# A change to a kernel

A Trainium2 kernel in raw Bass. Each change is traced through the code before it is run; then its result is given, and at the end why.

## The inputs

From the reference program:

~~~python
D_MODEL = 1024
BATCH = 1
SEQ = 256
DEPTH = 1
N_META = 16
A_HEADS = 4
A_DK = 64
A_DV = 2 * A_DK
B_HEADS = 4
B_DQ = 128
B_DC = 256
B_DV = 128
IDX_HEADS = 8
IDX_DIM = 64
IDX_TOPK_MAX = 256
REL_BUCKETS = 32
REL_MAX_DIST = 128
N_BIAS_HEADS = A_HEADS + B_HEADS
D_FF = 2816
Q_BLOCK = 128
EPS = 1e-6
A_SCALE = A_DK ** -0.5
B_SCALE = B_DC ** -0.5
IN_SIZES = (
    A_HEADS * 2 * A_DK,
    A_HEADS * 2 * A_DK,
    A_HEADS * A_DV,
    B_HEADS * B_DQ,
    B_DC,
    IDX_HEADS * IDX_DIM,
    IDX_DIM,
    IDX_HEADS,
)
N_IN = sum(IN_SIZES)
IN_SPLITS = [int(v) for v in np.cumsum(IN_SIZES)[:-1]]
D_MIX = A_HEADS * A_DV + B_HEADS * B_DV
DEPTH_2 = 2
CHUNK = 64
A_HEADS_2 = 8
A_NOPE = 64
A_ROPE = 32
A_VDIM = 64
A_QLORA = 256
A_KVLORA = 128
ROPE_THETA = 10000.0
B_DIM = 64
POOL_WINDOWS = (2, 4, 8, 16)
POOL_CH = 64
A_WIDTH = A_HEADS_2 * A_VDIM
B_WIDTH = B_HEADS * B_DIM
C_WIDTH = len(POOL_WINDOWS) * POOL_CH
D_MIX_2 = A_WIDTH + B_WIDTH + C_WIDTH
N_GROUPS = 4
def setup_inputs(seed=0):
    out = dict(first_inputs(seed))
    for name, value in second_inputs(seed + 1).items():
        if name != "x":
            out[name + "_2"] = value
    return out
def setup_inputs(seed=0):
    import zlib
    import numpy as np
    out = dict(_drawn_inputs(seed))
    spreads = {}
    factors = {'b_kv_norm': 6.527,
     'b_q_norm': 4.509,
     'ffn2_norm': 2.79,
     'norm1_g_2': 3.168,
     'q_norm_g_2': 5.958,
     'kv_norm_g_2': 3.924,
     'pool_scale_2': 3.251,
     'b_group_2': 23.12,
     'b_expert_2': 23.821,
     'final_g_2': 7.846,
     'a_q_norm': 3.691,
     'a_k_norm': 3.504,
     'a_subln': 3.77,
     'norm2_g_2': 6.884}
    for name, (base, spread) in spreads.items():
        noise = np.random.default_rng([zlib.crc32(name.encode()), seed]).standard_normal(out[name].shape)
        drawn = base * np.exp(spread * noise) if base else spread * noise
        out[name] = __import__('jax').numpy.asarray(drawn.astype(out[name].dtype))
    for name, factor in factors.items():
        out[name] = (out[name] * factor).astype(out[name].dtype)
    return out
~~~

## The kernel

This version passes the check below. Parts that the changes do not touch are left out, as marked.

~~~python
from contextlib import ExitStack
import math
import numpy as np
import concourse.bass as bass
from concourse import mybir
F32 = mybir.dt.float32
F32R = mybir.dt.float32r
I32 = mybir.dt.int32
BF16 = mybir.dt.bfloat16
ALU = mybir.AluOpType
ACT = mybir.ActivationFunctionType
AX_X = mybir.AxisListType.X
P = 128
D = 1024
KT = D // P
NMETA, SEQ = 16, 256
T1 = NMETA + SEQ
T2 = SEQ
D_FF = 2816
FT = D_FF // P
FC = FT // 2
CH = KT * 256
AH, ADK, ADV = 4, 64, 128
BH, BDC = 4, 256
IH, TOPK = 8, 64
TOKENS1 = [(0, 128), (128, 128), (256, T1 - 256)]
BLOCKS1 = [(NMETA, 128), (NMETA + 128, 128)]
BLOCKS2 = [(0, 128), (128, 128)]
MH = 8
SH = 4
# ... lines 31 to 38 left out
EPS = 1e-6
LAM0 = 0.8 - 0.6 * math.exp(0.0)
GX = 384
ROW = 512
# ... lines 43 to 46 left out
G_AQ, G_AK, G_BKV, G_BQ, G_SUB = 64, 65, 66, 68, 70
G_QN, G_KVN, G_PS = 71, 75, 77
G_LAM = 81
# ... lines 50 to 57 stand in the diff
C_COS = C_NM + 384
# ... lines 59 to 61 left out
C_BE = C_IO + CAP
# ... lines 63 to 68 stand in the diff
    return ap.broadcast_to(shape)
def constants():
    c = np.zeros((P, C_ALL), np.float32)
# ... lines 72 to 78 stand in the diff
    c[:64, C_M2 + 192:C_M2 + 256] = NEG
    q = np.arange(T2)
    c[:, C_NM:C_NM + T2] = np.where(p[:, None] < q[None, :], 0.0, NEG)
    c[:, C_NM + T2:C_NM + 384] = np.where(p[:, None] < p[None, :], 0.0, NEG)
    inv = (np.float32(10000.0) ** (-np.arange(0, 32, 2, dtype=np.float32) / np.float32(32))).astype(np.float32)
    ang = np.arange(T2, dtype=np.float32)[:, None] * inv[None, :]
    cos, sin = np.cos(ang).T, np.sin(ang).T
    cos2, sin2 = np.concatenate([cos, cos]), np.concatenate([-sin, sin])
    s = 96.0 ** -0.5
    for j, t in enumerate((cos2 * s, sin2 * s, cos2, sin2)):
        c[64:96, C_COS + j * T2:C_COS + (j + 1) * T2] = t
    for g, w in enumerate((2, 4, 8, 16)):
        r = slice(64 * (g % 2), 64 * (g % 2) + 64)
        c[r, C_IC + (g // 2) * T2:C_IC + (g // 2 + 1) * T2] = 1.0 / np.minimum(q + 1.0, w)
    c[:, C_FO:C_FO + 32] = 32 - np.arange(32)
    n = 383 - np.arange(ROW)
    nf = np.maximum(n, 1).astype(np.float32)
    large = 16 + (np.log(nf / np.float32(16)) / np.float32(math.log(8)) * np.float32(16)).astype(np.int32)
    bucket = np.where(np.maximum(n, 0) < 16, np.maximum(n, 0), np.minimum(large, 31))
    b = np.zeros((32, 2 * ROW), np.float32)
    b[:, C_OH:C_OH + ROW] = np.arange(32)[:, None] == bucket[None, :]
# ... lines 100 to 107 stand in the diff
            if name not in sems:
                sems[name] = ctx.enter_context(nc.semaphore(name))
            return sems[name]
        def sb(name, shape, dt=F32):
# ... lines 112 to 114 left out
        xn = sb("xn", [P, KT, T1])
        sq = sb("sq", [P, 10, T1])
        root = sb("root", [P, 2, T1])
        rstd = sb("rstd", [P, 2, T1])
        mixT = sb("mixT", [P, KT, T1])
        G = sb("G", [P, 8, GX])
        cst = sb("cst", [P, C_ALL])
        gn = sb("gn", [P, G_ALL])
        w_uk = sb("w_uk", [P, 4, 256])
        w_uv = sb("w_uv", [P, 4, 2, P])
# ... lines 125 to 151 left out
        at = {}
# ... lines 153 to 167 left out
        uT = carve("uT", 0, 18, T1)
        va = carve("va", at["uT"], 3, 512)
        ikT = carve("ikT", at["va"], T1)
        iw = carve("iw", at["ikT"], 3, IH)
        qlT = carve("qlT", at["iw"], 8, T1)
# ... lines 173 to 178 stand in the diff
        aT = carve("aT", at["a_sb"], 2, 384)
        gb = carve("gb", at["aT"], 2, 272)
        score = carve("score", W0, 272)
        rel = carve("rel", W0 + 272, 4, 272)
# ... lines 183 to 224 left out
        otok = carve("otok", 0, 2, D)
# ... lines 226 to 244 stand in the diff
        X_LO = [0, 4]
        used = 0
        units = 0
        MOE_AT = []
# ... lines 249 to 260 left out
        def plan_proj(per_chunk):
            nonlocal units
            for n in per_chunk:
                units += n
                freed.append(("proj_ready", units))
# ... lines 266 to 272 stand in the diff
        A_FFN2 = len(freed)
        plan_ffn(1, 2)
        A_IN2, A_OUT2 = [], []
# ... lines 276 to 285 left out
        U1, U2 = sum(PER1), sum(PER2)
        SAVED2 = U2 - 2
        slot_of, loads_of, wait_of = [], [], []
        last = [None] * NS2
        count = [0] * NS2
        turn = 0
# ... lines 292 to 321 left out
        def up_view(n):
            return chunk(n).rearrange("p (k n) -> p k n", k=KT)
# ... lines 324 to 327 left out
        def loaded(eng, n):
            eng.wait_ge(slot_sem(n), 16 * loads_of[n])
        units_all = []
# ... lines 331 to 355 left out
        def unit_m(i, h):
            q0, nq = BLOCKS2[i]
            L = q0 + nq
            b = 64 * (h % 2)
            return dict(
                maps=1, nq=nq, L=L, q0=q0, kind="m", h=h, i=i,
                score=[[(qcat[0:96, h, q0:q0 + nq], kcat[0:96, h, 0:L])]],
                bias=cst[:, C_M2 + P * (1 - i):C_M2 + 256],
                v=[lambda k, nk: vm[0:nk, k, 64 * h:64 * h + 64]], base=b, M=64,
# ... lines 365 to 370 stand in the diff
        def steps(segment, *stages):
            a, b = segment
            for s in range(a, b + max(lag for _, lag in stages)):
                for stage, lag in stages:
                    if a <= s - lag < b:
                        stage(s - lag)
        def qcols(i):
            q0, nq = BLOCKS1[i]
            return q0, nq, q0 + nq
# ... lines 380 to 395 left out
        def _(pool):
            n_chain = 0
            def link(ins):
                nonlocal n_chain
                n_chain += 1
                ins.then_inc(S("pool_chain"), 1)
                pool.wait_ge(S("pool_chain"), n_chain)
# ... lines 403 to 405 left out
            src = spread(bias_rows.rearrange("(a h) n -> a (h n)", a=1), 0, P)
            pool.dma_start(bias_skew, src).then_inc(S("bias_skew_written"), 16)
            pool.wait_ge(S("bias_skew_written"), 16)
            for h in range(8):
                src = bass.AP(bias_skew.tensor, 127 + ROW * h, [[8 * ROW - 1, P], [1, GX]])
                pool.dma_start(G[:, h, :], src).then_inc(S("G_loaded"), 16)
            for g in range(*SEG_B):
                u = units_all[g]
                pool.wait_ge(S("G_loaded"), 16 * 8)
# ... lines 415 to 422 stand in the diff
                pool.wait_ge(S("small2_loaded"), 16 * (l + 1))
# ... lines 424 to 459 left out
        def _(act):
            n_chain = 0
            def link(ins):
                nonlocal n_chain
                n_chain += 1
                ins.then_inc(S("act_chain"), 1)
                act.wait_ge(S("act_chain"), n_chain)
# ... lines 467 to 473 left out
            act.dma_start(w_uk[:], wuk).then_inc(S("wuk_loaded"), 16)
            act.dma_start(w_uv[:], wuv).then_inc(S("wuv_loaded"), 16)
            act.dma_start(sm[:], small2[0]).then_inc(S("small2_loaded"), 16)
            for d in range(KT):
                act.wait_ge(S("xT_ready"), d + 1)
                copy(hT[:, d, :], bank[d][:, 0:T1], ACT.Copy).then_inc(S("input_saved"), 1)
# ... lines 480 to 491 stand in the diff
                off, T = span[n]
                for half in range(2):
                    if n == 0:
                        act.wait_ge(S("input_saved"), 4 * (half + 1))
                    else:
                        act.wait_ge(S("residual_ready"), 8 * (n - 1) + 4 * (half + 1))
# ... lines 498 to 500 left out
                    act.wait_ge(S("gains_loaded"), 16)
# ... lines 502 to 508 stand in the diff
                copy(w_hi[:, q % 2, :], chunk((A_FFN1, A_FFN2)[f] + q), ACT.Copy).then_inc(S("w_hi_ready"), 1)
# ... lines 510 to 538 left out
            def save(u, *ops):
                act.wait_ge(S("proj_ready"), u + 1)
                for op in ops[:-1]:
                    link(op())
                ops[-1]().then_inc(S("proj_saved"), 1)
# ... lines 544 to 569 left out
            def save_o(g):
# ... lines 571 to 573 left out
                src = bank[6 + g % 2][b:b + M, 0:nq * len(u["v"])]
                if len(u["v"]) == 2:
                    src = src.rearrange("p (c n) -> p c n", c=2)
                if u["kind"] == "a":
                    link(copy(u["out"], src, ACT.Copy))
                    copy(sq[:, u["h"], P * u["i"]:P * u["i"] + nq], src, ACT.Square).then_inc(S("o_saved"), 1)
                else:
                    copy(u["out"], src, ACT.Copy).then_inc(S("o_saved"), 1)
            squares(0)
# ... lines 583 to 640 stand in the diff
                squares(3 + 2 * l)
                u = U1 + U2 * l
# ... lines 643 to 653 left out
                save(u, lambda: copy(vb.rearrange("p t n -> p (t n)"), bank[u % 8][:, :], ACT.Copy))
                u += 1
                act.wait_ge(S("pad_ready"), l + 1)
# ... lines 657 to 664 stand in the diff
                                         bank[2 * (n % 2)][0:64, :].rearrange("p (h n) -> p h n", h=2),
                                         ACT.Copy, scale=96.0 ** -0.5).then_inc(S("q_nope_saved"), 1)
# ... lines 667 to 747 left out
        def _(pe):
            mm = nc.tensor.matmul
            def token_sum(dst, lhs, tiles, T):
                for j, t in enumerate(tiles):
                    ins = mm(dst, lhs, sq[:, t, 0:T], start=(j == 0), stop=(j == len(tiles) - 1))
                return ins
# ... lines 754 to 761 left out
            def ffn(f, at, n):
# ... lines 763 to 777 left out
                for c in range(FC):
# ... lines 779 to 781 left out
                    for h in range(2):
                        for d in range(KT):
                            last = c == FC - 1 and h == 1
                            ins = split_mm(bank[d][:, 0:FW[f]], down_part(w_hi, q)[:, h, P * d:P * d + P],
                                           down_part(w_lo, q)[:, h, P * d:P * d + P], 2 * (c % 4) + h, c == 0 and h == 0, last)
                            if last:
                                ins.then_inc(S("y_ready"), 1)
                    if c < FC - 1:
                        ins.then_inc(S("down_used"), 1)
            def split_mm(dst, hi, lo, k, first, last):
                T = dst.shape[1]
# ... lines 793 to 817 stand in the diff
                    pe.wait_ge(S("rotary_read"), 2 * ((base - U1) // U2) + 1)
            def feature_unit(u, base, at, c0, T, n=None, off=0):
# ... lines 820 to 829 stand in the diff
                if g >= 2:
                    pe.wait_ge(S("scores_taken"), g - 1)
                for m in range(u["maps"]):
                    parts = u["score"][m]
                    for j, (lhs, rhs) in enumerate(parts):
                        ins = mm(bank[2 * (g % 2) + m][0:u["nq"], 0:u["L"]], lhs, rhs,
                                 start=(j == 0), stop=(j == len(parts) - 1))
                ins.then_inc(S("scores_ready"), 1)
# ... lines 838 to 847 left out
            def pv(g):
                u = units_all[g]
                pe.wait_ge(S("aT_saved"), g + 1)
                if g >= 2:
                    pe.wait_ge(S("o_saved"), g - 1)
                nq, b, M = u["nq"], u["base"], u["M"]
                kts = key_tiles(u)
                for c, v in enumerate(u["v"]):
                    for k, nk in kts:
                        ins = mm(bank[6 + g % 2][b:b + M, nq * c:nq * c + nq], v(k, nk), aT[0:nk, g % 2, nq * k:nq * k + nq],
                                 start=(k == 0), stop=(k == len(kts) - 1))
                ins.then_inc(S("o_ready"), 1)
# ... lines 860 to 869 left out
# ... lines 870 to 949 stand in the diff
                n1 = 3 + 2 * l
                norm(n1)
                base = U1 + U2 * l
# ... lines 953 to 1021 left out
                for h in range(SH):
# ... lines 1023 to 1025 left out
                    mm(bank[h][:, P:T2], ones, ln[:, h, T2:384], start=False, stop=True,
                       skip_group_check=True).then_inc(S("later_ready"), 1)
                for h in range(SH):
                    b = 64 * (h % 2)
                    pe.wait_ge(S("stick_ready"), SH * l + h + 1)
                    mm(bank[4 + h][b:b + 64, 0:T2], vb[:, 0, 64 * h:64 * h + 64], ln[:, h, 0:T2], start=True, stop=True)
                    mm(bank[4 + h][b:b + 64, P:T2], vb[:, 1, 64 * h:64 * h + 64], ln[:, h, T2:384], start=False, stop=True,
                       skip_group_check=True).then_inc(S("stick_o_ready"), 1)
                pe.wait_ge(S("pool_d_ready"), l + 1)
# ... lines 1035 to 1041 stand in the diff
                for t in range(2):
                    for k in range(KT):
                        ins = mm(bank[0][:, 36 * t:36 * t + 36], xn[:, k, P * t:P * t + P], w_rt[:, k, :],
# ... lines 1045 to 1180 left out
        def _(dve):
            n_chain = 0
            V = nc.vector
            def link(ins):
                nonlocal n_chain
                n_chain += 1
# ... lines 1187 to 1196 stand in the diff
                off, T = span[n]
# ... lines 1198 to 1239 left out
                    split_hid(f, c + 2)
# ... lines 1241 to 1249 stand in the diff
                dve.wait_ge(S("scores_ready"), g + 1)
                nq, L = u["nq"], u["L"]
                bias = u["bias"]
                if u["kind"] == "b":
                    dve.wait_ge(S("bias_ready"), g - SEG_B[0] + 1)
                    bias = gb[0:nq, g % 2, 0:L]
# ... lines 1256 to 1302 left out
            V.tensor_tensor(btab[:, :], bank[7][0:8, :], bcst[0:8, C_OM:C_OM + ROW], ALU.add).then_inc(S("bias_rows_ready"), 1)
            norm(0)
# ... lines 1305 to 1326 stand in the diff
                for h in range(IH):
                    n = IH * i + h
                    dve.wait_ge(S("relu_ready"), n + 1)
                    prev = cst[0:nq, C_CM + 2 * P - q0:C_CM + 2 * P - q0 + L] if h == 0 else s
                    V.scalar_tensor_tensor(s, rel[0:nq, n % 4, 0:L], iw[0:nq, i, h:h + 1], prev, ALU.mult, ALU.add
                                           ).then_inc(S("score_added"), 1)
                    dve.wait_ge(S("score_added"), n + 1)
                for r in range(TOPK // 8):
                    link(V.max(top8[0:nq, :], s))
# ... lines 1336 to 1348 stand in the diff
            residual(2, 2, 0.5)
            for l in range(LAYERS):
                norm(3 + 2 * l)
                base = U1 + U2 * l
# ... lines 1353 to 1534 left out
def _pad_cols(w, n):
    return np.concatenate([w, np.zeros((w.shape[0], n - w.shape[1]), w.dtype)], axis=1)
def _pairs(a, b):
    return np.stack([a, b], axis=1).reshape(-1, P, CH)
def _layout(i):
    col = lambda v: np.ascontiguousarray(v.reshape(-1, P).T)
    parts = []
    for f in ("ffn1", "ffn2"):
# ... lines 1543 to 1549 stand in the diff
        w = i["w_in_2"][l]
        w = np.concatenate([w[:, 0:256], _pad_cols(w[:, 256:416], 256), w[:, 416:1440]], axis=1)
        stream += [_chunks(w), _row_chunks(i["w_out_2"][l])]
# ... lines 1553 to 1556 left out
        stream.append(np.concatenate([gu, d], axis=1).reshape(QUADS * QCH, P, CH))
# ... lines 1558 to 1572 left out
    rows = [i[f"a_lambda_{k}"][0] for k in ("q1", "k1", "q2", "k2")]
    for l in range(LAYERS):
        rows += [i["b_group_2"][l], i["b_expert_2"][l]]
    gains = [col(v) for v in norms] + [twice(i["a_q_norm"][0]), twice(i["a_k_norm"][0]), col(i["b_kv_norm"][0]),
                                       col(i["b_q_norm"][0]), col(i["a_subln"][0])]
    gains += [col(i["q_norm_g_2"][l]) for l in range(LAYERS)] + [col(i["kv_norm_g_2"][l]) for l in range(LAYERS)]
# ... lines 1579 to 1589 stand in the diff
        "wuv": i["b_w_uv"][0].reshape(4, 2, P, P).transpose(2, 0, 1, 3),
        "small2": np.stack(small2),
    }
def kernel(**inputs):
# ... lines 1594 to 1597 left out
    for name, a in _layout({k: np.asarray(v) for k, v in inputs.items()}).items():
        a = np.ascontiguousarray(a)
        arrays[f"in_{name}"] = a
        args.append(nc.dram_tensor(f"in_{name}", a.shape, mybir.dt.from_np(a.dtype), kind="ExternalInput").ap())
# ... lines 1602 to 1605 left out
~~~

## The check

Each version is built for the chip and then run in the instruction-level simulator with its race detector on. The run must end, and the outputs must be finite and agree with the reference within bounds. A version can fail by a data race, a semaphore race, a deadlock, NaN or inf, wrong values, a read of memory that it has not written, or a refusal by the build. The simulator fills memory that was never written with NaN and refuses most reads of bytes that still belong to an earlier tile.

## Change 1, to the kernel above

~~~diff
--- before.py
+++ after.py
@@ -50,8 +50,9 @@
 G_RB = G_LAM + 4 * ADK
 G_EPS = G_RB + LAYERS * 36
 EPS_AT = {1024: 0, 64: 1, 256: 2, 128: 3}
-G_ALL = G_EPS + len(EPS_AT)
-C_ID, C_ONE, C_BD, C_UP = 0, 128, 256, 384
+G_EPSH = G_EPS + len(EPS_AT)
+G_ALL = G_EPSH + 1
+C_ID, C_ONE, C_PICK, C_UP = 0, 128, 256, 384
 C_CM = 512
 C_M2 = C_CM + GX
 C_NM = C_M2 + 256
@@ -63,6 +64,8 @@
 C_ALL = C_BE + P
 C_OH = 0
 C_OM = ROW
+SPREADS = 8
+ROW_Q, ROW_C = 32, 36
 def spread(ap, axis, n):
     shape = list(ap.shape)
     shape[axis] = n
@@ -72,7 +75,9 @@
     p = np.arange(P)
     c[:, C_ID:C_ID + P] = np.eye(P)
     c[:, C_ONE:C_ONE + P] = 1.0
-    c[:, C_BD:C_BD + P] = (p[:, None] // 64) == (p[None, :] // 64)
+    c[0:64, C_PICK + 30] = 1.0
+    c[64:128, C_PICK + 31] = 1.0
+    c[:, C_PICK + 62 + 31] = 1.0
     c[:, C_UP:C_UP + P] = p[:, None] >= p[None, :]
     x = np.arange(GX)
     c[:, C_CM:C_CM + GX] = np.where(p[:, None] + 256 - x[None, :] >= 0, 0.0, NEG)
@@ -100,8 +105,15 @@
     b[:, C_OM:C_OM + ROW] = np.where(n >= 0, 0.0, NEG)
     c[:, C_IO:C_IO + CAP] = np.arange(CAP)
     c[:, C_BE:C_BE + P] = p[:, None] < p[None, :]
-    return c, b
-def build(nc, stream, gains, consts, bias_consts, x_tok, rel_bias, wuk, wuv, small2, out):
+    r = np.zeros((64, SPREADS, P), np.float32)
+    for t in range(8):
+        r[2 * t, t, 0:64] = 1.0
+        r[2 * t + 1, t, 64:128] = 1.0
+    r[ROW_C, BH, :] = 1.0
+    for h in range(BH):
+        r[ROW_Q + h, h, :] = 1.0
+    return c, b, r.reshape(64, SPREADS * P)
+def build(nc, stream, gains, consts, bias_consts, row_consts, x_tok, rel_bias, wuk, wuv, small2, out):
     with ExitStack() as ctx:
         sems = {}
         def S(name):
@@ -173,6 +185,7 @@
         ctok = carve("ctok", at["qlT"], 3, BDC)
         selb = carve("selb", at["ctok"], 3, T1)
         olT = carve("olT", at["selb"], 8, T1)
+        ql_sq = olT
         W0 = at["olT"]
         s_sb = carve("s_sb", W0, 2, 2, 272)
         a_sb = carve("a_sb", at["s_sb"], 2, 272)
@@ -226,19 +239,27 @@
         mix_flat = mixT.rearrange("p a b -> p (a b)")
         btab = mix_flat[0:8, 0:ROW]
         bcst = mix_flat[0:32, ROW:3 * ROW]
+        row_mat = mix_flat[0:64, 4 * T1:4 * T1 + SPREADS * P]
         assert AR - 3 * CH >= at["posm"]
         flat = lambda v: v.rearrange("p a b -> p (a b)")[:, 0:CH]
         slot_at = [ring[:, j, :] for j in range(NS)]
         slot_at += [flat(G), flat(mixT), flat(sq)] + [arena[:, AR - (j + 1) * CH:AR - j * CH] for j in range(3)]
         bank = [ctx.enter_context(nc.psum_tensor(f"bank{i}", [P, 512], F32)) for i in range(8)]
+        def y_half(d):
+            return bank[d // 2][:, T2 * (d % 2):T2 * (d % 2) + T2]
+        def sub_half(h):
+            return bank[1 + 2 * (h // 2)][:, T2 * (h % 2):T2 * (h % 2) + T2]
         bias_rows = nc.dram_tensor("bias_rows", (8, ROW), F32).ap()
         bias_skew = nc.dram_tensor("bias_skew", (P, 8 * ROW), F32).ap()
         comb_dram = nc.dram_tensor("comb_dram", (LAYERS, NE, T2), F32).ap()
         ident, ones = cst[:, C_ID:C_ID + P], cst[:, C_ONE:C_ONE + P]
-        bd64, upper = cst[:, C_BD:C_BD + P], cst[:, C_UP:C_UP + P]
+        upper = cst[:, C_UP:C_UP + P]
+        def pick_halves(t):
+            return cst[:, C_PICK + 30 - 2 * t:C_PICK + 62 - 2 * t]
+        def pick_all(row):
+            return cst[:, C_PICK + 62 + 31 - row:C_PICK + 62 + 63 - row]
         def gain(c):
             return gn[:, c:c + 1]
-        TOK1 = [(NMETA, T2)] * 4 + [(0, T1)] * 4 + [(NMETA, T2)] * 4 + [(0, T1)] * 2 + [(NMETA, T2)] * 4
         span = [(0, T1)] * 2 + [(NMETA, T2)] * 6
         freed = []
         used_at = [0, 0]
@@ -266,7 +287,7 @@
         A_FFN1 = len(freed)
         plan_ffn(0, 0)
         A_IN1 = len(freed)
-        PER1 = [2, 2, 2, 2, 3, 3, 2, 2, 2, 2, 2, 2]
+        PER1 = [2, 2, 2, 2, 2, 2, 2, 2, 2, 2, 5, 0]
         plan_proj(PER1)
         A_OUT1 = len(freed)
         plan_down(1, 4)
@@ -365,6 +386,10 @@
                 out=mixT[b:b + 64, h // 2, q0:q0 + nq])
         SEG_A = seg([unit_a(i, h) for i in range(2) for h in range(AH)])
         SEG_B = seg([unit_b(i, h) for i in range(2) for h in range(BH)])
+        SEG_1 = (SEG_A[0], SEG_B[1])
+        SUBLN = SEG_B[0] + 1
+        HEADS_ROOT, SUBLN_ROOT = 3, 4
+        SPREAD_USED = [2, 4, 6, 8, 10] + [11 + n for n in range(2 * AH)]
         SEG_M = [seg([unit_m(i, h) for i in range(2) for h in range(MH)]) for l in range(LAYERS)]
         def key_tiles(u):
             return [(k, min(P, u["L"] - P * k)) for k in range((u["L"] + P - 1) // P)]
@@ -415,8 +440,6 @@
                 pool.wait_ge(S("selected"), u["i"] + 1)
                 if g - SEG_B[0] >= 2:
                     pool.wait_ge(S("scores_taken"), g - 1)
-                else:
-                    pool.wait_ge(S("subln_done"), AH)
                 nc.gpsimd.tensor_tensor(gb[0:u["nq"], g % 2, 0:u["L"]], block_bias(4 + u["h"], u["i"], u["nq"], u["L"]),
                                         selb[0:u["nq"], u["i"], 0:u["L"]], ALU.add).then_inc(S("bias_ready"), 1)
             for l in range(LAYERS):
@@ -480,12 +503,13 @@
             act.wait_ge(S("lam_sums_ready"), 1)
             copy(lamb[:, 2:4], lamb[:, 0:2], ACT.Exp).then_inc(S("lam_exp_ready"), 1)
             n_root = 0
-            def take_root(src, width, ready, v):
+            def take_root(src, eps, ready, v, r0=0):
                 nonlocal n_root
                 act.wait_ge(S(ready), v)
                 if n_root >= 2:
                     act.wait_ge(S("root_used"), n_root - 1)
-                nc.scalar.activation(root[:, n_root % 2, 0:src.shape[1]], src, ACT.Sqrt, bias=gain(G_EPS + EPS_AT[width])
+                r1 = r0 + src.shape[0]
+                nc.scalar.activation(root[r0:r1, n_root % 2, 0:src.shape[1]], src, ACT.Sqrt, bias=gn[r0:r1, eps:eps + 1]
                                      ).then_inc(S("root_ready"), 1)
                 n_root += 1
             def squares(n):
@@ -502,7 +526,7 @@
                 if n in (0, 2):
                     split_w(n // 2, 0)
                     split_w(n // 2, 1)
-                take_root(bank[0][:, 0:T], D, "sumsq_ready", n + 1)
+                take_root(bank[0][:, 0:T], G_EPS + EPS_AT[D], "sumsq_ready", n + 1)
             def split_w(f, q):
                 loaded(act, (A_FFN1, A_FFN2)[f] + q)
                 part_free(act, f, q)
@@ -583,58 +607,58 @@
             ffn(0)
             squares(1)
             act.wait_ge(S("bias_rows_written"), 16)
-            u = 0
-            for t in range(8):
-                off, T = TOK1[t]
-                save(u, lambda: copy(uT[:, t, off:T1], bank[u % 8][:, 0:T], ACT.Copy),
-                     lambda: copy(sq[:, t, 0:T], bank[u % 8][:, 0:T], ACT.Square))
-                u += 1
-            for c in range(2):
-                for t, (q0, nq) in enumerate(TOKENS1):
-                    save(u, lambda: copy(va[0:nq, t, 256 * c:256 * c + 256], bank[u % 8][0:nq, 0:256], ACT.Copy))
-                    u += 1
+            act.dma_start(row_mat, row_consts).then_inc(S("rows_loaded"), 16)
+            def relu(n):
+                q0, nq, L = qcols(n // IH)
+                act.wait_ge(S("dots_ready"), n + 1)
+                if n >= 4:
+                    act.wait_ge(S("score_added"), n - 3)
+                nc.scalar.activation(rel[0:nq, n % 4, 0:L], bank[4 + n % 2][0:nq, 0:L], ACT.Relu, scale=0.125
+                                     ).then_inc(S("relu_ready"), 1)
+            def save_latent(t):
+                act.wait_ge(S("qlat_ready"), t + 1)
+                link(copy(qlT[:, t, NMETA:T1], bank[4 + t % 2][:, 0:T2], ACT.Copy))
+                copy(ql_sq[:, t, 0:T2], bank[4 + t % 2][:, 0:T2], ACT.Square).then_inc(S("qlat_saved"), 1)
             for t in range(4):
-                save(u, lambda: copy(uT[:, 8 + t, NMETA:T1], bank[u % 8][:, 0:T2], ACT.Copy))
-                u += 1
+                save(t, lambda: copy(uT[:, 14 + t, NMETA:T1], bank[t % 4][:, 0:T2], ACT.Copy))
+            save(4, lambda: copy(ikT[:, :], bank[0][:, 0:T1], ACT.Copy))
+            save(5, lambda: nc.scalar.activation(iw[:, 0:2, :], bank[1][:, 0:16].rearrange("p (t n) -> p t n", t=2),
+                                                 ACT.Copy, scale=IH ** -0.5))
             for t in range(2):
-                save(u, lambda: copy(uT[:, 12 + t, :], bank[u % 8][:, 0:T1], ACT.Copy),
-                     lambda: copy(sq[:, 8 + t, :], bank[u % 8][:, 0:T1], ACT.Square))
-                u += 1
+                save(6 + t, lambda: copy(uT[:, 12 + t, :], bank[2 + t][:, 0:T1], ACT.Copy),
+                     lambda: copy(sq[:, 8 + t, :], bank[2 + t][:, 0:T1], ACT.Square))
+                for h in range(4):
+                    relu(4 * t + h)
             for t in range(4):
-                save(u, lambda: copy(uT[:, 14 + t, NMETA:T1], bank[u % 8][:, 0:T2], ACT.Copy))
-                u += 1
-            save(u, lambda: copy(ikT[:, :], bank[u % 8][:, 0:T1], ACT.Copy))
-            u += 1
-            iwb = bank[u % 8][:, 0:16].rearrange("p (t n) -> p t n", t=2)
-            save(u, lambda: nc.scalar.activation(iw[:, 0:2, :], iwb, ACT.Copy, scale=IH ** -0.5))
-            for t in range(8):
-                take_root(bank[t][:, 0:TOK1[t][1]], ADK, "norm1_psum", t + 1)
-            take_root(bank[0][:, 0:T1], BDC, "normc_psum", 1)
-            for t in range(8):
-                act.wait_ge(S("qlat_ready"), t + 1)
-                link(copy(qlT[:, t, NMETA:T1], bank[t][:, 0:T2], ACT.Copy))
-                copy(sq[:, t, 0:T2], bank[t][:, 0:T2], ACT.Square).then_inc(S("qlat_saved"), 1)
-            for h in range(BH):
-                take_root(bank[h][:, 0:T2], BDC, "normq_psum", h + 1)
-            for t, (q0, nq) in enumerate(TOKENS1):
-                act.wait_ge(S("ctok_ready"), t + 1)
-                copy(ctok[0:nq, t, :], bank[4 + t][0:nq, 0:BDC], ACT.Copy).then_inc(S("ctok_saved"), 1)
-            for i in range(2):
-                q0, nq, L = qcols(i)
-                for h in range(IH):
-                    n = IH * i + h
-                    act.wait_ge(S("dots_ready"), n + 1)
-                    if n >= 4:
-                        act.wait_ge(S("score_added"), n - 3)
-                    nc.scalar.activation(rel[0:nq, n % 4, 0:L], bank[n % 4][0:nq, 0:L], ACT.Relu, scale=0.125
-                                         ).then_inc(S("relu_ready"), 1)
-            steps(SEG_A, (save_T, 2), (save_o, 3), (exps, 0))
-            for h in range(AH):
-                take_root(bank[h][:, 0:T2], ADV, "subln_psum", h + 1)
-            steps(SEG_B, (save_T, 2), (save_o, 3), (exps, 0))
+                save(8 + t, lambda: copy(uT[:, 8 + t, NMETA:T1], bank[t][:, 0:T2], ACT.Copy))
+                if t >= 2:
+                    for h in range(4):
+                        relu(4 * t + h)
+            for t in range(4):
+                save(12 + t, lambda: copy(uT[:, t, NMETA:T1], bank[t][:, 0:T2], ACT.Copy),
+                     lambda: copy(sq[:, t, 0:T2], bank[t][:, 0:T2], ACT.Square))
+                for j in range(2):
+                    save_latent(2 * t + j)
+            for t in range(4):
+                save(16 + t, lambda: copy(uT[:, 4 + t, :], bank[t][:, 0:T1], ACT.Copy),
+                     lambda: copy(sq[:, 4 + t, :], bank[t][:, 0:T1], ACT.Square))
+            save(20, lambda: copy(va[:, 0, 0:256], bank[0][:, 0:256], ACT.Copy))
+            take_root(bank[7][0:64, 0:T1], G_EPSH, "head_sums", 1)
+            save(21, lambda: copy(va[:, 1, 0:256], bank[1][:, 0:256], ACT.Copy))
+            save(22, lambda: copy(va[:, 0, 256:512], bank[2][:, 0:256], ACT.Copy))
+            save(23, lambda: copy(va[:, 1, 256:512], bank[3][:, 0:256], ACT.Copy))
+            save(24, lambda: copy(va[0:16, 2, 0:256], bank[0][0:16, 0:256], ACT.Copy),
+                 lambda: copy(va[0:16, 2, 256:512], bank[0][32:48, 0:256], ACT.Copy))
+            act.wait_ge(S("ctok_ready"), 1)
+            link(copy(ctok[:, 0:2, :], bank[6].rearrange("p (t n) -> p t n", t=2), ACT.Copy))
+            copy(ctok[0:16, 2, :], bank[7][0:16, 0:BDC], ACT.Copy).then_inc(S("ctok_saved"), 1)
+            def subln_root(g):
+                if g == SUBLN:
+                    take_root(bank[1][32:64, 0:T2], G_EPS + EPS_AT[ADV], "head_sums", 2, r0=32)
+            steps(SEG_1, (save_T, 2), (save_o, 3), (exps, 0), (subln_root, 3))
             for h in range(BH):
                 act.wait_ge(S("ob_ready"), h + 1)
-                copy(mixT[:, 4 + h, 0:T2], bank[h][:, 0:T2], ACT.Copy).then_inc(S("ob_saved"), 1)
+                copy(mixT[:, 4 + h, 0:T2], bank[4 + h][:, 0:T2], ACT.Copy).then_inc(S("ob_saved"), 1)
             squares(2)
             ffn(1)
             for l in range(LAYERS):
@@ -657,8 +681,8 @@
                 for t in range(2):
                     save(u, lambda: copy(upad[:, t, 16:272], v(u), ACT.Copy))
                     u += 1
-                take_root(bank[0][:, 0:T2], 256, "norm_lat_psum", 2 * l + 1)
-                take_root(bank[1][:, 0:T2], 128, "norm_lat_psum", 2 * l + 2)
+                take_root(bank[0][:, 0:T2], G_EPS + EPS_AT[256], "norm_lat_psum", 2 * l + 1)
+                take_root(bank[1][:, 0:T2], G_EPS + EPS_AT[128], "norm_lat_psum", 2 * l + 2)
                 for n in range(4):
                     act.wait_ge(S("q_up_ready"), 4 * l + n + 1)
                     nc.scalar.activation(qcat[0:64, 2 * n:2 * n + 2, :],
@@ -793,25 +817,26 @@
                 mm(dst, hi, r_hi[:, k, 0:T], start=first, stop=False)
                 mm(dst, hi, r_lo[:, k, 0:T], start=False, stop=False)
                 return mm(dst, lo, r_hi[:, k, 0:T], start=False, stop=last)
-            def down(at, chunks, rhs, T, ready):
-                for name, v in ready:
-                    pe.wait_ge(S(name), v)
+            def down(at, chunks, rhs, ready):
                 for c in range(chunks):
                     loaded(pe, at + c)
                     w = down_view(at + c)
                     for f in range(2):
+                        for name, v in ready(2 * c + f):
+                            pe.wait_ge(S(name), v)
                         for d in range(KT):
                             first, last = c == 0 and f == 0, c == chunks - 1 and f == 1
-                            ins = mm(bank[d][:, 0:T], w[:, f, P * d:P * d + P], rhs[:, 2 * c + f, 0:T],
-                                     start=first, stop=last)
+                            ins = mm(y_half(d), w[:, f, P * d:P * d + P], rhs[:, 2 * c + f, 0:T2],
+                                     start=first and d % 2 == 0, stop=last, skip_group_check=True)
                             if last:
                                 ins.then_inc(S("y_ready"), 1)
                     if c < chunks - 1:
                         ins.then_inc(S("down_used"), 1)
             def bank_free(u, base):
                 held = u - base - 8
-                if held >= 0 and base < U1:
-                    pe.wait_ge(S("proj_saved"), held + 1)
+                if base < U1:
+                    if u >= 4:
+                        pe.wait_ge(S("proj_saved"), u - 3)
                 elif 0 <= held < 3:
                     pe.wait_ge(S("proj_saved"), U1 + SAVED2 * ((base - U1) // U2) + held + 1)
                 elif held == 3:
@@ -820,10 +845,11 @@
                 bank_free(u, base)
                 w = up_view(at)
                 loaded(pe, at)
+                b = u % 4 if base < U1 else u % 8
                 for k in range(KT):
                     if n is not None:
                         pe.wait_ge(S("xn_ready"), KT * n + k + 1)
-                    ins = mm(bank[u % 8][:, 0:T], w[:, k, c0:c0 + P], xn[:, k, off:off + T], start=(k == 0), stop=(k == KT - 1))
+                    ins = mm(bank[b][:, 0:T], w[:, k, c0:c0 + P], xn[:, k, off:off + T], start=(k == 0), stop=(k == KT - 1))
                 ins.then_inc(S("proj_ready"), 1)
             def scores(g):
                 u = units_all[g]
@@ -870,80 +896,140 @@
             pe.wait_ge(S("bias_rows_ready"), 1)
             ffn(0, A_FFN1, 0)
             norm(1)
-            u = 0
-            for t in range(8):
-                feature_unit(u, 0, A_IN1 + t // 2, P * (t % 2), TOK1[t][1], n=1 if t == 0 else None, off=TOK1[t][0])
-                u += 1
-            for c in range(2):
-                at_ = A_IN1 + 4 + c
-                for t, (q0, nq) in enumerate(TOKENS1):
-                    bank_free(u, 0)
-                    loaded(pe, at_)
-                    for k in range(KT):
-                        ins = mm(bank[u % 8][0:nq, 0:256], xn[:, k, q0:q0 + nq], up_view(at_)[:, k, :],
-                                 start=(k == 0), stop=(k == KT - 1))
-                    ins.then_inc(S("proj_ready"), 1)
-                    u += 1
-            for t in range(10):
-                feature_unit(u, 0, A_IN1 + 6 + t // 2, P * (t % 2), TOK1[8 + t][1], off=TOK1[8 + t][0])
-                u += 1
-            w = up_view(A_IN1 + 11)
-            loaded(pe, A_IN1 + 11)
-            bank_free(u, 0)
-            for half in range(2):
+            def dots(n):
+                i, h = n // IH, n % IH
+                q0, nq, L = qcols(i)
+                b = 64 * (h % 2)
+                if n >= 2:
+                    pe.wait_ge(S("relu_ready"), n - 1)
+                mm(bank[4 + n % 2][0:nq, 0:L], uT[b:b + 64, 14 + h // 2, q0:q0 + nq], ikT[b:b + 64, 0:L],
+                   start=True, stop=True).then_inc(S("dots_ready"), 1)
+            def latent(t):
+                if t >= 2:
+                    pe.wait_ge(S("qlat_saved"), t - 1)
+                mm(bank[4 + t % 2][:, 0:T2], w_uk[:, t // 2, P * (t % 2):P * (t % 2) + P], uT[:, 8 + t // 2, NMETA:T1],
+                   start=True, stop=True).then_inc(S("qlat_ready"), 1)
+            def latent_sum(t):
+                return mm(bank[7][32:64, 0:T2], pick_all(t // 2), ql_sq[:, t, 0:T2], start=False, stop=(t == 7),
+                          skip_group_check=True)
+            def head_sum(t):
+                T = T2 if t < 4 else T1
+                return mm(bank[7][0:32, 0:T], pick_halves(t), sq[:, t, 0:T], start=(t == 0), stop=(t == 7),
+                          skip_group_check=True)
+            def spread_row(n, mat, rows, T):
+                if n >= 2:
+                    pe.wait_ge(S("spread_used"), SPREAD_USED[n - 2])
+                mm(bank[4 + n % 2][:, 0:T], row_mat[rows:rows + 32, P * mat:P * mat + P], rstd[rows:rows + 32, 0, 0:T],
+                   start=True, stop=True).then_inc(S("spread_ready"), 1)
+            at_in = A_IN1
+            for t in range(4):
+                feature_unit(t, 0, at_in + t // 2, P * (t % 2), T2, n=1 if t == 0 else None, off=NMETA)
+            at_in = A_IN1 + 2
+            feature_unit(4, 0, at_in, 0, T1)
+            bank_free(5, 0)
+            for t, (q0, nq) in enumerate(BLOCKS1):
                 for k in range(KT):
-                    ins = mm(bank[u % 8][64 * half:64 * half + 64, 0:T1], w[:, k, 0:64], xn[:, k, :],
+                    ins = mm(bank[1][0:nq, 8 * t:8 * t + 8], xn[:, k, q0:q0 + nq], up_view(at_in)[:, k, P:P + 8],
                              start=(k == 0), stop=(k == KT - 1))
             ins.then_inc(S("proj_ready"), 1)
-            u += 1
-            bank_free(u, 0)
-            for t, (q0, nq) in enumerate(BLOCKS1):
+            for t in range(2):
+                feature_unit(6 + t, 0, A_IN1 + 3, P * t, T1)
+                if t == 0:
+                    pe.wait_ge(S("proj_saved"), 6)
+                for h in range(4):
+                    dots(4 * t + h)
+            for t in range(4):
+                feature_unit(8 + t, 0, A_IN1 + 4 + t // 2, P * (t % 2), T2, off=NMETA)
+                if t >= 2:
+                    for h in range(4):
+                        dots(4 * t + h)
+            pe.wait_ge(S("wuk_loaded"), 16)
+            pe.wait_ge(S("relu_ready"), 2 * IH)
+            pe.wait_ge(S("proj_saved"), 8)
+            for t in range(2):
+                mm(bank[7][32:64, 0:T1], pick_all(ROW_C - 32), sq[:, 8 + t, :], start=(t == 0), stop=False,
+                   skip_group_check=True)
+            for t in range(4):
+                feature_unit(12 + t, 0, A_IN1 + 6 + t // 2, P * (t % 2), T2, off=NMETA)
+                pe.wait_ge(S("proj_saved"), 12)
+                for j in range(2):
+                    latent(2 * t + j)
+            for t in range(4):
+                feature_unit(16 + t, 0, A_IN1 + 8 + t // 2, P * (t % 2), T1)
+                pe.wait_ge(S("proj_saved"), 16)
+                head_sum(t)
+                pe.wait_ge(S("qlat_saved"), 2 * t + 2)
+                for j in range(2):
+                    latent_sum(2 * t + j)
+            def value_unit(u, c, t):
+                q0, nq = TOKENS1[t]
+                bank_free(u, 0)
+                loaded(pe, A_IN1 + 10 + c)
                 for k in range(KT):
-                    ins = mm(bank[u % 8][0:nq, 8 * t:8 * t + 8], xn[:, k, q0:q0 + nq], w[:, k, 64:72],
+                    ins = mm(bank[u % 4][:, 0:256], xn[:, k, q0:q0 + nq], up_view(A_IN1 + 10 + c)[:, k, :],
+                             start=(k == 0), stop=(k == KT - 1))
+                ins.then_inc(S("proj_ready"), 1)
+            value_unit(20, 0, 0)
+            pe.wait_ge(S("proj_saved"), 20)
+            for t in range(4):
+                ins = head_sum(4 + t)
+            ins.then_inc(S("head_sums"), 1)
+            value_unit(21, 0, 1)
+            value_unit(22, 1, 0)
+            pe.wait_ge(S("rows_loaded"), 16)
+            pe.wait_ge(S("root_used"), HEADS_ROOT)
+            spread_row(0, BH, 32, T1)
+            spread_row(1, 0, ROW_Q, T2)
+            value_unit(23, 1, 1)
+            for h in range(1, BH):
+                spread_row(1 + h, h, ROW_Q, T2)
+            bank_free(24, 0)
+            q0, nq = TOKENS1[2]
+            for k in range(KT):
+                for c in range(2):
+                    ins = mm(bank[0][32 * c:32 * c + nq, 0:256], xn[:, k, q0:q0 + nq], up_view(A_IN1 + 10 + c)[:, k, :],
                              start=(k == 0), stop=(k == KT - 1))
             ins.then_inc(S("proj_ready"), 1)
+            for h in range(AH):
+                spread_row(5 + 2 * h, 4 + h, 0, T1)
+                spread_row(6 + 2 * h, h, 0, T2)
+            pe.wait_ge(S("spread_used"), SPREAD_USED[0])
+            for t, (q0, nq) in enumerate(TOKENS1):
+                dst = bank[6][:, 256 * t:256 * t + 256] if t < 2 else bank[7][0:nq, 0:256]
+                for c in range(2):
+                    ins = nc.tensor.transpose(dst[:, P * c:P * c + P], uT[:, 12 + c, q0:q0 + nq], ident)
+            ins.then_inc(S("ctok_ready"), 1)
             pe.wait_ge(S("proj_saved"), U1)
-            for t in range(8):
-                mm(bank[t][:, 0:TOK1[t][1]], bd64, sq[:, t, 0:TOK1[t][1]], start=True, stop=True).then_inc(S("norm1_psum"), 1)
-            pe.wait_ge(S("norm1_done"), 1)
-            token_sum(bank[0][:, 0:T1], ones, (8, 9), T1).then_inc(S("normc_psum"), 1)
-            pe.wait_ge(S("wuk_loaded"), 16)
-            pe.wait_ge(S("normc_done"), 2)
-            pe.wait_ge(S("norm1_done"), 8)
-            for t in range(8):
-                mm(bank[t][:, 0:T2], w_uk[:, t // 2, P * (t % 2):P * (t % 2) + P], uT[:, 8 + t // 2, NMETA:T1],
-                   start=True, stop=True).then_inc(S("qlat_ready"), 1)
-            pe.wait_ge(S("qlat_saved"), 8)
-            for h in range(BH):
-                token_sum(bank[h][:, 0:T2], ones, (2 * h, 2 * h + 1), T2).then_inc(S("normq_psum"), 1)
-            for t, (q0, nq) in enumerate(TOKENS1):
-                for c in range(2):
-                    ins = nc.tensor.transpose(bank[4 + t][0:nq, P * c:P * c + P], uT[:, 12 + c, q0:q0 + nq], ident)
-                ins.then_inc(S("ctok_ready"), 1)
-            pe.wait_ge(S("normq_done"), 8)
-            for i in range(2):
-                q0, nq, L = qcols(i)
-                for h in range(IH):
-                    n, b = IH * i + h, 64 * (h % 2)
-                    if n >= 4:
-                        pe.wait_ge(S("relu_ready"), n - 3)
-                    mm(bank[n % 4][0:nq, 0:L], uT[b:b + 64, 14 + h // 2, q0:q0 + nq], ikT[b:b + 64, 0:L],
-                       start=True, stop=True).then_inc(S("dots_ready"), 1)
-            pe.wait_ge(S("relu_ready"), 2 * IH)
-            pe.wait_ge(S("ctok_saved"), 3)
-            steps(SEG_A, (scores, 0), (turn, 2), (pv, 3))
-            pe.wait_ge(S("o_saved"), SEG_A[1])
-            for h in range(AH):
-                mm(bank[h][:, 0:T2], ones, sq[:, h, 0:T2], start=True, stop=True).then_inc(S("subln_psum"), 1)
-            pe.wait_ge(S("subln_done"), AH)
-            steps(SEG_B, (scores, 0), (turn, 2), (pv, 3))
+            pe.wait_ge(S("spread_used"), SPREAD_USED[4])
+            def scores_1(g):
+                u = units_all[g]
+                if g < AH:
+                    pe.wait_ge(S("spread_used"), SPREAD_USED[6 + 2 * g])
+                scores(g)
+            def pv_1(g):
+                if g == SEG_B[0]:
+                    pe.wait_ge(S("ctok_saved"), 1)
+                pv(g)
+            def subln(g):
+                if g == SUBLN:
+                    pe.wait_ge(S("o_saved"), SEG_A[1])
+                    pe.wait_ge(S("scores_taken"), SEG_A[1])
+                    for h in range(AH):
+                        ins = mm(bank[1][32:64, 0:T2], pick_all(h), sq[:, h, 0:T2], start=(h == 0), stop=(h == AH - 1))
+                    ins.then_inc(S("head_sums"), 1)
+                if g == SUBLN + 2:
+                    pe.wait_ge(S("root_used"), SUBLN_ROOT)
+                    for h in range(AH):
+                        mm(sub_half(h), row_mat[32:64, P * h:P * h + P], rstd[32:64, 0, 0:T2], start=True, stop=True
+                           ).then_inc(S("subln_psum"), 1)
+            steps(SEG_1, (scores_1, 0), (turn, 2), (pv_1, 3), (subln, 3))
             pe.wait_ge(S("o_saved"), SEG_B[1])
             pe.wait_ge(S("wuv_loaded"), 16)
             for h in range(BH):
                 for c in range(2):
-                    ins = mm(bank[h][:, 0:T2], w_uv[:, h, c, :], olT[:, 2 * h + c, 0:T2], start=(c == 0), stop=(c == 1))
+                    ins = mm(bank[4 + h][:, 0:T2], w_uv[:, h, c, :], olT[:, 2 * h + c, 0:T2], start=(c == 0), stop=(c == 1))
                 ins.then_inc(S("ob_ready"), 1)
-            down(A_OUT1, 4, mixT, T2, [("ob_saved", BH), ("subln_done", AH)])
+            down(A_OUT1, 4, mixT, lambda k: [("subln_done", AH)] if k == 0 else [("ob_saved", k - 3)] if k >= 4 else [])
             norm(2)
             ffn(1, A_FFN2, 2)
             for l in range(LAYERS):
@@ -1035,7 +1121,8 @@
                 for t in range(2):
                     ins = mm(bank[0][:, T2 * t:T2 * t + T2], w_pool[:, t, :], pd[:, t, :], start=True, stop=True)
                 ins.then_inc(S("pool_y_ready"), 1)
-                down(A_OUT2[l], 4, mixT, T2, [("stick_saved", SH * (l + 1)), ("pool_saved", 2 * (l + 1))])
+                down(A_OUT2[l], 4, mixT,
+                     lambda k: [("stick_saved", SH * (l + 1)), ("pool_saved", 2 * (l + 1))] if k == 0 else [])
                 n2 = 4 + 2 * l
                 norm(n2)
                 pe.wait_ge(S("xn_ready"), KT * (n2 + 1))
@@ -1187,10 +1274,10 @@
                 ins.then_inc(S("dve_chain"), 1)
                 dve.wait_ge(S("dve_chain"), n_chain)
             n_root = 0
-            def inv_rms(dst, T=T1):
+            def inv_rms(dst, T=T1, r0=0, r1=P):
                 nonlocal n_root
                 dve.wait_ge(S("root_ready"), n_root + 1)
-                V.reciprocal(dst, root[:, n_root % 2, 0:T]).then_inc(S("root_used"), 1)
+                V.reciprocal(dst, root[r0:r1, n_root % 2, 0:T]).then_inc(S("root_used"), 1)
                 n_root += 1
                 dve.wait_ge(S("root_used"), n_root)
             def norm(n):
@@ -1241,9 +1328,10 @@
             def residual(k, r, factor):
                 off, T = span[r]
                 for d in range(KT):
-                    dve.wait_ge(S("y_ready"), 8 * k + d + 1)
+                    halves = k not in (0, 2)
+                    dve.wait_ge(S("y_ready"), 8 * k + (2 * (d // 2) + 2 if halves else d + 1))
                     h = hT[:, d, 0 if T == T1 else off:T1]
-                    V.scalar_tensor_tensor(h, bank[d][:, 0:T], factor, h, ALU.mult, ALU.add
+                    V.scalar_tensor_tensor(h, y_half(d) if halves else bank[d][:, 0:T], factor, h, ALU.mult, ALU.add
                                            ).then_inc(S("residual_ready"), 1)
             def maxes(g):
                 u = units_all[g]
@@ -1305,22 +1393,6 @@
             ffn(0)
             residual(0, 0, 0.5)
             norm(1)
-            for t in range(8):
-                off, T = TOK1[t]
-                inv_rms(rstd[:, t % 2, 0:T], T)
-                V.scalar_tensor_tensor(uT[:, t, off:T1], uT[:, t, off:T1], gain(G_AQ if t < 4 else G_AK), rstd[:, t % 2, 0:T],
-                                       ALU.mult, ALU.mult).then_inc(S("norm1_done"), 1)
-            dve.wait_ge(S("norm1_done"), 8)
-            inv_rms(rstd[:, 0, :])
-            for t in range(2):
-                V.scalar_tensor_tensor(uT[:, 12 + t, :], uT[:, 12 + t, :], gain(G_BKV + t), rstd[:, 0, :],
-                                       ALU.mult, ALU.mult).then_inc(S("normc_done"), 1)
-            for h in range(BH):
-                inv_rms(rstd[:, (h + 1) % 2, 0:T2], T2)
-                for t in range(2):
-                    V.scalar_tensor_tensor(qlT[:, 2 * h + t, NMETA:T1], qlT[:, 2 * h + t, NMETA:T1], gain(G_BQ + t),
-                                           rstd[:, (h + 1) % 2, 0:T2], ALU.mult, ALU.mult).then_inc(S("normq_done"), 1)
-            dve.wait_ge(S("normq_done"), 8)
             for i in range(2):
                 q0, nq, L = qcols(i)
                 s = score[0:nq, 0:L]
@@ -1336,13 +1408,31 @@
                     link(V.match_replace(s, top8[0:nq, :], s, TAKEN))
                 V.tensor_scalar(selb[0:nq, i, 0:L], s, 0.5 * TAKEN, NEG, ALU.is_gt, ALU.mult).then_inc(S("selected"), 1)
                 dve.wait_ge(S("selected"), i + 1)
+            inv_rms(rstd[0:64, 0, :], T1, 0, 64)
+            def apply_spread(n, dst, g, T):
+                dve.wait_ge(S("spread_ready"), n + 1)
+                V.scalar_tensor_tensor(dst, dst, gain(g), bank[4 + n % 2][:, 0:T], ALU.mult, ALU.mult
+                                       ).then_inc(S("spread_used"), 1)
+            for t in range(2):
+                apply_spread(0, uT[:, 12 + t, :], G_BKV + t, T1)
+            for h in range(BH):
+                for t in range(2):
+                    apply_spread(1 + h, qlT[:, 2 * h + t, NMETA:T1], G_BQ + t, T2)
+            for h in range(AH):
+                apply_spread(5 + 2 * h, uT[:, 4 + h, :], G_AK, T1)
+                apply_spread(6 + 2 * h, uT[:, h, NMETA:T1], G_AQ, T2)
+            def subln_inverse(g):
+                if g == SUBLN:
+                    inv_rms(rstd[32:64, 0, 0:T2], T2, 32, 64)
+            def subln_scale(g):
+                if g == SUBLN + 2:
+                    for h in range(AH):
+                        dve.wait_ge(S("subln_psum"), 2 * (h // 2) + 2)
+                        V.scalar_tensor_tensor(mixT[:, h, 0:T2], mixT[:, h, 0:T2], gain(G_SUB),
+                                               sub_half(h), ALU.mult, ALU.mult
+                                               ).then_inc(S("subln_done"), 1)
             dve.wait_ge(S("G_loaded"), 16 * 8)
-            steps(SEG_A, (weights, 2), (maxes, 0))
-            for h in range(AH):
-                inv_rms(rstd[:, h % 2, 0:T2], T2)
-                V.scalar_tensor_tensor(mixT[:, h, 0:T2], mixT[:, h, 0:T2], gain(G_SUB), rstd[:, h % 2, 0:T2],
-                                       ALU.mult, ALU.mult).then_inc(S("subln_done"), 1)
-            steps(SEG_B, (weights, 2), (maxes, 0))
+            steps(SEG_1, (weights, 2), (maxes, 0), (subln_inverse, 4), (subln_scale, 4))
             residual(1, 2, 1.0)
             norm(2)
             ffn(1)
@@ -1543,7 +1633,9 @@
         gu = _pairs(_chunks(i[f + "_w_gate"][0]), _chunks(i[f + "_w_up"][0]))
         parts.append([gu, _row_chunks(i[f + "_w_down"][0])])
     w_in = i["w_in"][0]
-    first_in = np.concatenate([w_in[:, 0:2816], _pad_cols(w_in[:, 2816:2888], 256)], axis=1)
+    key = w_in[:, 2816:2880]
+    first_in = np.concatenate([w_in[:, 2304:2816], _pad_cols(np.concatenate([key, key, w_in[:, 2880:2888]], axis=1), 256),
+                               w_in[:, 2048:2304], w_in[:, 1536:2048], w_in[:, 0:1536]], axis=1)
     stream = parts[0] + [_chunks(first_in), _row_chunks(i["w_out"][0])] + parts[1]
     small2 = []
     for l in range(LAYERS):
@@ -1579,11 +1671,17 @@
     gains += [col(i["pool_scale_2"][l]) for l in range(LAYERS)]
     gains.append(np.broadcast_to(np.concatenate(rows)[None], (P, 4 * ADK + LAYERS * 36)))
     gains.append(np.broadcast_to(np.array([w * EPS for w in EPS_AT], np.float32), (P, len(EPS_AT))))
+    eps = np.ones((P, 1), np.float32)
+    eps[0:16] = ADK * EPS
+    eps[ROW_C] = BDC * EPS
+    eps[ROW_Q:ROW_Q + BH] = BDC * EPS
+    gains.append(eps)
     return {
         "stream": np.concatenate(stream),
         "gains": np.concatenate(gains, axis=1),
         "consts": constants()[0],
         "bias_consts": constants()[1],
+        "row_consts": constants()[2],
         "x_tok": np.concatenate([i["meta_tokens"], i["x"][0]]),
         "rel_bias": i["rel_bias"],
         "wuk": i["b_w_uk"][0].transpose(1, 0, 2),
~~~

### Trace

1. Hunks in order.
- Constants: `G_EPSH` adds one column, `C_BD` becomes `C_PICK`, and `row_consts` is new.
- Views: `ql_sq = olT`, `row_mat` inside mixT, `y_half`, `sub_half`, `pick_halves`, `pick_all`. `TOK1` and `bd64` go.
- Plan: PER1 becomes ten 2s, then 5 and 0. `SEG_1`, `SPREAD_USED` and root numbers are added.
- Pool: the `subln_done` wait goes.
- ACT: partial `take_root`, a new save/relu/latent order, merged attention, ob in banks 4-7.
- PE: half-bank `down`, units in banks 0-3, dots, latents and spreads in 4-5, sums in 7, ctok in 6-7, subln inside the attention.
- DVE: partial `inv_rms`, half residuals, selection first, then spreads.
- Layout: columns of `w_in` reordered, eps column added.

2. Layout. The stream is index queries (512), key, key, weights padded to 256, c (256), b queries (512), then a q, k and v (1536): 3072 columns, 12 chunks. Units 0-3 read chunks 0-1, 4-5 chunk 2, 6-7 chunk 3, 8-11 chunks 4-5, 12-15 chunks 6-7, 16-19 chunks 8-9. Chunk 10 feeds 20, 21, 24 and chunk 11 feeds 22, 23, 24. PER1 totals 25, and chunks 10 and 11 are both freed at 25. `value_unit(22, 1, 0)` uses chunk 11 before 25, so the frees are right. ACT saves are 4+1+1+2+4+4+4+1+3+1 = 25.

3. Selectors. `pick_halves(7)` is columns 16..47 of the block, with ones at 30 and 31, positions 14 and 15. `pick_all(4)` is 89..120, its one at 93, position 4, so partition 36 = `ROW_C`. `pick_all(0)` ends at 124, inside 128. Row matrices: r[2t], r[2t+1] for heads, r[36] in matrix 4, r[32+h] in matrix h. Slices of 32 rows keep the two uses of matrix h apart. Eps rows 0..15, 32..35, 36 match. Other rows have eps 1, so the reciprocal is finite and is multiplied by 0.

4. `row_mat` memory. It covers 1088..2111 of mixT's 2176 columns. `bcst` covers 512..1535 and overlaps. Can the DMA overwrite `bcst` early? ACT first waits `bias_rows_written`. That follows the write of `btab`, hence DVE's read of `bcst` and the PE product that DVE consumed. A-heads write mixT tiles 0..3, columns below 1088. Tiles 4..7 are written after `ob_ready`, whose matmuls follow the subln spreads; matmuls complete in program order by the Trainium skill's TensorE page. Closed.

5. Unit banks. `pe.wait_ge(S("proj_saved"), u - 3)` for u>=4: unit 4 waits 1, unit 12 waits 9, unit 24 waits 21. The previous user of bank u%4 is saved. ACT reads the same banks: 6 and 7 in 2 and 3, 20..23 in 0..3, 24 in 0. Unit 24 puts c=1 at partitions 32..47, its own quadrant, so the two interleaved groups do not clear each other. ACT reads `bank[0][32:48]` into `va[0:16]`, both starts at quadrant boundaries.

6. Dots. After unit 6 PE waits `proj_saved` 6, covering uT 14..17, ikT, iw. dots(2) waits relu_ready 1; ACT reaches relu(0) after save(6), whose unit PE has issued. relu(4) waits score_added 1, which needs only relu_ready 1. relu(15) waits 12. DVE now begins with scoring, so no cycle. Bank 4 always takes row tile 0 and bank 5 row tile 64, and reuse waits for the relu.

7. Bank 7 bits. The c sums start at quadrant 1 over T1 columns, then latents accumulate over T2 without start. The c matmul added zeros to rows 32..35, and latents add zeros to row 36. Head sum t=0 starts quadrant 0 with 256 columns; t=4 goes to 272. Columns 256..271 had bits cleared by the start, so t=4 overwrites and t=5..7 add. The PSUM page gives clearing per bank and quadrant, so quadrant 1 survives. Columns 256..271 of quadrant 1 never see a stop; that page says the last flag has no effect.

8. Latents. They wait `relu_ready` 16 before banks 4-5, and `proj_saved` 12 for uT 8..11. latent(t) waits `qlat_saved` t-1. Squares go to `ql_sq`; latent_sum waits 2t+2. olT is next written at B's save_o, after o_ready from later PE work. W0 begins at olT's end, so score and rel are disjoint from it.

9. Spreads. Roots: norm0, norm1, heads, subln are 1, 2, 3, 4, as named. spread n waits the use of n-2: values 2,4,6,8,10,11..18. DVE performs 2 + 8 + 8 = 18 uses. scores_1(0) waits SPREAD_USED[6] = 12, that is k and q of head 0; g=3 waits 18. Different row tiles reach banks 4-5 only after that use wait. ctok transposes wait 2 uses, so uT 12-13 are normalised and ACT's root read of bank 7 has finished. pv writes bank 6 after `aT_saved`, behind ACT's ctok copies.

10. Merged attention. SUBLN = 9. On PE at s=12 the sum follows pv(9) and waits o_saved 8 and scores_taken 8. B uses one map, banks 0 and 2, so bank 1 is free. ACT takes the root at s=12 after exps(12), which needs scores(12), already issued. DVE inverts at s=13. PE spreads at s=14 after turn(12), which needs weights(12), DVE's s=14 work, and that follows the inversion without needing the spread. DVE scales at s=15 after 2 then 4 increments, so PE is no longer writing that bank. No cycle. DVE s runs to 19, covering 15.

11. Pool. The first two B biases now wait only G_loaded and selected. gb starts after aT, beyond rel's end (W0+1360 against W0+2400). The third waits scores_taken. Closed.

12. Half-bank down. d even starts and clears the bank; d odd finds clear bits in columns 256..511 and overwrites; later rows add. `y_ready` is awaited for both halves, so DVE never reads a bank under PE writing. subln_done is awaited at k=0, before banks 1 and 3; ob sits in 4-7; mixT tile k waits ob_saved k-3. norm(2) writes bank 0 after residual pieces 0..3.

13. Second layers. `halves = k not in (0, 2)` would also govern a residual of the second layers; those lines are left out. The unit base moves from 26 to 25, shifting u % 8 banks; waits printed are relative to the base. Other readers are left out, as are any remaining uses of `bd64`.

14. Weighing. No printed line gives a fault. The riskiest access is the shared bank 7 accumulation read by `take_root(bank[7][0:64, 0:T1], ...)`, closed by quadrant-wise clearing and `head_sums` raised after the last of both groups. The remaining doubt lies in unseen second-layer lines. The forecast is a pass.

Verdict before the run: it passes the check (chance of passing: 77 in 100).

### Result

The version passed the check. It also gave the right result on a Trainium2 chip.

## Why change 1 passed

A near version deadlocked:

~~~text
DeadlockException: Deadlock detected!
simulate(): machine quiescent with 25 timeline(s) still parked — deadlock:
  Core 0: PE waits for DVE, DVE waits for PE.
  The program has branches, so an instruction said to be still to come may never run.
  Core 0: PE is stuck at I-4639 (Matmult, kernel.py:1023): subln_done (Sem229) is 0 and must be >= 1. DVE I-15190 (TensorScalarPtr, kernel.py:1431) would add 1, but comes 4 instructions after I-15185, where DVE is stuck; 3 more instructions would add to it.
  Core 0: DVE is stuck at I-15185 (EventSemaphore, just before kernel.
~~~

From that version to this one:

~~~diff
--- before.py
+++ after.py
@@ -248,4 +248,6 @@
         def y_half(d):
             return bank[d // 2][:, T2 * (d % 2):T2 * (d % 2) + T2]
+        def sub_half(h):
+            return bank[1 + 2 * (h // 2)][:, T2 * (h % 2):T2 * (h % 2) + T2]
         bias_rows = nc.dram_tensor("bias_rows", (8, ROW), F32).ap()
         bias_skew = nc.dram_tensor("bias_skew", (P, 8 * ROW), F32).ap()
@@ -1019,7 +1021,5 @@
                     pe.wait_ge(S("root_used"), SUBLN_ROOT)
                     for h in range(AH):
-                        if h >= 2:
-                            pe.wait_ge(S("subln_done"), h - 1)
-                        mm(bank[1 + 2 * (h % 2)][:, 0:T2], row_mat[32:64, P * h:P * h + P], rstd[32:64, 0, 0:T2], start=True, stop=True
+                        mm(sub_half(h), row_mat[32:64, P * h:P * h + P], rstd[32:64, 0, 0:T2], start=True, stop=True
                            ).then_inc(S("subln_psum"), 1)
             steps(SEG_1, (scores_1, 0), (turn, 2), (pv_1, 3), (subln, 3))
@@ -1428,7 +1428,7 @@
                 if g == SUBLN + 2:
                     for h in range(AH):
-                        dve.wait_ge(S("subln_psum"), h + 1)
+                        dve.wait_ge(S("subln_psum"), 2 * (h // 2) + 2)
                         V.scalar_tensor_tensor(mixT[:, h, 0:T2], mixT[:, h, 0:T2], gain(G_SUB),
-                                               bank[1 + 2 * (h % 2)][:, 0:T2], ALU.mult, ALU.mult
+                                               sub_half(h), ALU.mult, ALU.mult
                                                ).then_inc(S("subln_done"), 1)
             dve.wait_ge(S("G_loaded"), 16 * 8)
~~~

The easiest place to break is the subln work inside the merged attention loop. PE's `subln` has lag 3, so with `SUBLN` = 9 it issues the four spread matmuls for g = 11 at step 14. DVE's `subln_scale` has lag 4, so it runs at step 15, after `maxes(15)`. That call opens with `dve.wait_ge(S("scores_ready"), g + 1)`, value 16, which PE raises only in its own step 15.

The near version used only columns 0 to 255 of banks 1 and 3, so heads 0 and 2 shared one region and heads 1 and 3 the other, and it made PE wait `subln_done` ≥ 1 before h = 2. The message shows that PE wait at 0, and DVE stuck 4 instructions before the increment. Its DVE line is cut off; the wait for `scores_ready` 16 is the likely partner.

`sub_half(h)` puts heads 0, 1 in the halves of bank 1 and heads 2, 3 in bank 3, so after its wait for `root_used`, which DVE raises in its step 13, PE issues all four with no wait on DVE between them. DVE waits `2 * (h // 2) + 2`, so PE has finished a bank before it is read. The second `start=True` in a bank clears bits, not data, by the Trainium skill's PSUM page. The deciding rule comes from the code: in-order queues must not wait on each other's later steps.

The trace in hindsight. The forecast was right. Step 10 decided it: it placed the spreads at PE step 14, the scaling at DVE step 15, and saw that the inversion at step 13 does not need the spread. It did not name `maxes(15)` and `scores_ready` 16, the dependence that makes a return wait on `subln_done` fatal. "B uses one map" in step 10, the `norm(2)` order in step 12 and the doubts of step 13 rest on left-out lines. The pass settles for this check whether the base moving from 26 to 25, the unseen `bd64` users and the later residuals break anything. The chip result was right too.

To carry over. When extra stages are merged into a software-pipelined loop, write each engine's step number for every new wait, and check that no engine waits for work its partner does only after needing that engine's next step. Where all results fit in PSUM halves, check that the reader waits for every write to the bank.
